# A change to a kernel

A Trainium2 kernel in raw Bass. Each change is traced through the code before it is run; then its result is given, and at the end why.

## The inputs

From the reference program:

~~~python
D_MODEL = 1024
BATCH = 1
SEQ = 256
DEPTH = 2
GRID_W = 64
CTX_LEN = 256
MIX_WIDTH = D_MODEL
RWKV_WIDTH = MIX_WIDTH // 2
CONV_WIDTH = MIX_WIDTH - RWKV_WIDTH
HEAD_SIZE = 64
RWKV_HEADS = RWKV_WIDTH // HEAD_SIZE
DECAY_LORA = 64
ICLR_LORA = 64
GATE_LORA = 128
CONV_K = 3
D_FF = 7 * D_MODEL // 2
N_EXPERTS = 8
TOP_K = 2
N_DENSE = (DEPTH + 1) // 2
N_MOE = DEPTH // 2
DN_ALPHA = (2 * DEPTH) ** 0.25
DN_BETA = (8 * DEPTH) ** -0.25
LN_EPS = 1e-5
GN_EPS = 64e-5
NORM_EPS = 1e-12
PROJ_SIZES = (RWKV_WIDTH, RWKV_WIDTH, RWKV_WIDTH, 2 * DECAY_LORA, 2 * ICLR_LORA, GATE_LORA, CONV_WIDTH, CONV_WIDTH, CONV_WIDTH)
PROJ_COLS = sum(PROJ_SIZES)
SPLIT_IDX = tuple(sum(PROJ_SIZES[:i + 1]) for i in range(len(PROJ_SIZES) - 1))
VALUE_GROUPS = (2, 8)
kernel_name = "hybrid_rwkv7_shortconv_moe_deepnorm_dit"
~~~

The reference program's inputs, by name, type and shape:

~~~text
x: float32 [1, 256, 1024]
c: float32 [1, 1024]
ctx: float32 [1, 256, 1024]
c_ctx: float32 [1024]
w_mod: float32 [2, 1024, 6144]
b_mod: float32 [2, 6144]
w_in: float32 [2, 1024, 3456]
rk_w0: float32 [2, 2, 512]
rk_w2: float32 [2, 2, 64, 512]
rk_a0: float32 [2, 2, 512]
rk_a2: float32 [2, 2, 64, 512]
rk_kk: float32 [2, 512]
rk_ka: float32 [2, 512]
rk_rk: float32 [2, 8, 64]
rk_g2: float32 [2, 128, 512]
rk_lnx_g: float32 [2, 512]
rk_lnx_b: float32 [2, 512]
conv_w: float32 [2, 3, 512]
w_out: float32 [2, 1024, 1024]
ln1_g: float32 [2, 1024]
ln1_b: float32 [2, 1024]
ln2_g: float32 [2, 1024]
ln2_b: float32 [2, 1024]
ffn_w1: float32 [1, 1024, 3584]
ffn_w3: float32 [1, 1024, 3584]
ffn_w2: float32 [1, 3584, 1024]
router_w: float32 [1, 1024, 8]
router_b: float32 [1, 8]
moe_w1: float32 [1, 8, 1024, 3584]
moe_w3: float32 [1, 8, 1024, 3584]
moe_w2: float32 [1, 8, 3584, 1024]
~~~

## The kernel

This version passes the check below. Parts that the changes do not touch are left out, as marked.

~~~python
import concourse.bass as bass
from concourse import mybir
from contextlib import ExitStack
def hybrid_kernel(nc, x, c, ctx, c_ctx, w_mod, b_mod, w_in, rk_w0, rk_w2, rk_a0, rk_a2, rk_kk, rk_ka, rk_rk, rk_g2,
                  rk_lnx_g, rk_lnx_b, conv_w, w_out, ln1_g, ln1_b, ln2_g, ln2_b, ffn_w1, ffn_w3, ffn_w2,
                  router_w, router_b, moe_w1, moe_w3, moe_w2, out):
    fp32 = mybir.dt.float32
    i32 = mybir.dt.int32
    f32r = mybir.dt.float32r
    ALU = mybir.AluOpType
    ACT = mybir.ActivationFunctionType
    AX = mybir.AxisListType
    P = 128
    L = w_mod.shape[0]
    D = x.shape[2]
    KD = D // P
    TC, TL = ctx.shape[1], x.shape[1]
    T = TC + TL
# ... lines 19 to 22 left out
    NT = T // P
    GRID = 64
    FF = ffn_w1.shape[2]
    NE = moe_w1.shape[1]
# ... lines 27 to 30 left out
    UNIT = 2048
    MRING = 7
    MUNIT = 4096
    SLOTS = 96
    CHUNKS = [(c, min(1024, FF - c)) for c in range(0, FF, 1024)]
    BIG = 1.0e6
    es = ExitStack()
    with es:
        def sb(name, shape, dt=fp32):
            return es.enter_context(nc.sbuf_tensor(name, shape, dt))
        sems = {}
        def sem(name):
            if name not in sems:
                sems[name] = es.enter_context(nc.semaphore(name))
            return sems[name]
        def wait(eng, name, value):
            if isinstance(value, int) and value <= 0:
# ... lines 48 to 53 stand in the diff
        tri_c = sb("tri_c", [P, 4, HS])
        above = sb("above", [P, P])
        ident_c = sb("ident_c", [P, HS])
# ... lines 57 to 61 left out
        mc = sb("mc", [P, L, 2, 6 * KD])
# ... lines 63 to 69 left out
        at = 0
# ... lines 71 to 79 left out
        o_hb = o_x + 2 * NP * NT * (P + 1)
        o_mix = o_hb + KD * T
# ... lines 82 to 89 left out
        def area(off, *dims):
            n = 1
            for d in dims:
                n *= d
            assert off + n <= SIZE, (off, n)
            v = arena[:, off:off + n]
            if len(dims) == 1:
                return v
            names = "abcdef"[:len(dims)]
            return v.rearrange(f"p ({' '.join(names)}) -> p {' '.join(names)}", **dict(zip(names, dims)))
# ... lines 100 to 102 left out
        X = area(o_x, KD, T)
# ... lines 104 to 163 left out
        ps = es.enter_context(nc.psum_tensor("bank", [P, 8, 512], fp32))
        bank = [ps[:, i, :] for i in range(8)]
        def pk(b, *dims):
            names = "abcdef"[:len(dims)]
            n = 1
            for d in dims:
                n *= d
            return bank[b][:, 0:n].rearrange(f"p ({' '.join(names)}) -> p {' '.join(names)}", **dict(zip(names, dims)))
# ... lines 172 to 239 left out
        def split_hi(act, i):
# ... lines 241 to 246 left out
            act.activation(split_views(key)[0], slot_view(key), ACT.Copy).then_inc(sem("w_hi"), 1)
        def split_lo(pool, i):
            hi, lo = split_views(splits[i][0])
            pool.wait_ge(sem("w_hi"), i + 1)
            pool.tensor_tensor(lo, slot_view(splits[i][0]), hi, ALU.subtract).then_inc(sem("w_lo"), 1)
# ... lines 252 to 268 left out
        def half(i):
            return slice(HS * i, HS * i + HS)
        def blk(i):
            return slice(32 * i, 32 * i + 32)
# ... lines 273 to 295 left out
        NI = NE + TL * 2 // SLOTS
        NC = len(CHUNKS)
        rw = sb("rw", [P, KD, NE])
        rb = sb("rb", [P, NE])
        o_m = o_ring + 14 * UNIT
        table_at = [o_m + 5888]
        def table(*dims):
            n = 1
            for d in dims:
                n *= d
            v = area(table_at[0], *dims)
            table_at[0] += n
            return v
        logit = table(2, NE)
        top_v = table(2, 8)
        top_i = table(2, 8).bitcast(mybir.dt.uint32)
        top_f = table(2, 8)
# ... lines 313 to 339 stand in the diff
            return MUNIT // (D if kind == "w2" else CHUNKS[s][1])
        def units_of(kind, s):
            n = (CHUNKS[s][1] if kind == "w2" else D) // P // unit_rows((kind, s, 0))
            return [(kind, s, part) for part in range(n)]
        order = []
        for s in range(NC):
# ... lines 346 to 348 left out
        order += units_of("w2", NC - 1)
# ... lines 350 to 364 left out
        def moe_sp(sp):
            def load(e, i, j):
                kind, s, part = order[j]
                r0, n = P * unit_rows(order[j]) * part, P * unit_rows(order[j])
                if kind == "w2":
                    w, rows, cols = moe_w2, slice(CHUNKS[s][0] + r0, CHUNKS[s][0] + r0 + n), slice(0, D)
                else:
                    w, rows, cols = moe_w1 if kind == "w1" else moe_w3, slice(r0, r0 + n), \
                        slice(CHUNKS[s][0], CHUNKS[s][0] + CHUNKS[s][1])
                src = w[0][bass.ds(e, 1)][0, rows, cols] if e is not None else w[0, 0, rows, cols]
                if i is not None:
                    sp.wait_ge(sem("m_unit"), NU * i + (j - MRING + 1))
                    sp.sem_inc(sem("m_turn"), 1)
                sp.dma_start(moe_slot(j), src.rearrange("(k p) n -> p k n", p=P)) \
                  .then_inc(sem(f"slot{j % MRING}"), 16)
            sp.wait_ge(sem("out_mm"), KD * L)
            for j in range(MRING):
                load(None, None, j)
            sp.wait_ge(sem("items"), 1)
            last = sp.value_load(it_i[0:1, 2 * NI:2 * NI + 1], min_val=NE - 1, max_val=NI - 1)
            with sp.Fori(0, last) as i:
                e = sp.value_load(it_i[0:1, bass.ds(i, 1)], min_val=0, max_val=NE - 1)
                for j in range(MRING, NU):
                    load(e, i, j)
                e1_ = sp.value_load(it_i[0:1, bass.ds(i + 1, 1)], min_val=0, max_val=NE - 1)
                for j in range(MRING):
                    load(e1_, i + 1, j)
# ... lines 392 to 397 stand in the diff
                    act.wait_ge(sem("xtkT"), 2 * t + h + 1)
# ... lines 399 to 404 stand in the diff
                    act.activation(XG[:, 4 * r:4 * r + 4, :], pk(r, 4, SLOTS), ACT.Copy).then_inc(sem("m_xg"), 1)
            def gate_rows(i, s):
                act.wait_ge(sem("m_tr"), NC * i + s + 1)
                src, n = turned(4, s)
                act.activation(GT[:, 0:n], src, ACT.Copy).then_inc(sem("m_gt"), 1)
            def item(i, more):
                for s in range(NC):
                    act.wait_ge(sem("m_unit"), NU * i + place[units_of("w1", s)[-1]] + 1)
                    act.wait_ge(sem("m_g"), NC * i + s + 1)
                    for src, cols in spans(0, s):
                        ins = act.activation(SGM[:, cols], src, ACT.Sigmoid)
# ... lines 416 to 435 stand in the diff
                    n = 2 * t + h
                    act.wait_ge(sem("outT"), n + 1)
                    ins = act.activation(OUTT[:, t, 512 * h:512 * h + 512], bank[n][:], ACT.Copy)
            ins.then_inc(sem("fin"), 1)
        def moe_dve(dve, ln_dve, modulate, link):
            modulate(1, 3, 3, 4, (1,), ("ln_x", 2 * KD), False)
# ... lines 442 to 455 stand in the diff
            dve.wait_ge(sem("router_mm"), 1)
            dve.wait_ge(sem("router_load"), 32)
            link(tt(logit, pk(0, 2, NE), rb[:, None, :].to_broadcast([P, 2, NE]), ALU.add))
# ... lines 459 to 462 left out
            tt(gw[:, 0, :], top_v[:, :, 1], top_v[:, :, 0], ALU.subtract).then_inc(sem("gate_d"), 1)
            for n in range(2):
                for t in range(2):
                    link(ts(one_hot[:, n, t], io[:, 0:NE], top_f[:, t, n:n + 1], None, ALU.is_equal))
            tt(chosen, one_hot[:, 0], one_hot[:, 1], ALU.add).then_inc(sem("chosen"), 1)
            dve.wait_ge(sem("rank_mm"), 1)
# ... lines 469 to 552 stand in the diff
            mm = nc.tensor.matmul
            pe.wait_ge(sem("router_load"), 32)
            pe.wait_ge(sem("h_ready"), 4 * KD)
            for t in range(2):
                for k in range(KD):
                    ins = mm(pk(0, 2, NE)[:, t], HB[:, k, TC + P * t:TC + P * (t + 1)], rw[:, k, :], start=(k == 0),
                             stop=(k == KD - 1))
            ins.then_inc(sem("router_mm"), 1)
            for t in range(2):
                for h in range(2):
                    wait(pe, "xtk", 2 * t + h - 1)
                    for k in range(4):
                        ins = nc.tensor.transpose(bank[1 + h][:, k * P:(k + 1) * P],
                                                  HB[:, 4 * h + k, TC + P * t:TC + P * (t + 1)], ident)
                    ins.then_inc(sem("xtkT"), 1)
            pe.wait_ge(sem("chosen"), 1)
            ps = pk(3, 3, NE)
            mm(ps[:, 0], above[:], chosen[:, 0], start=True, stop=True)
            mm(ps[:, 1], above[:], chosen[:, 1], start=True, stop=False)
# ... lines 572 to 603 stand in the diff
                        mm(bank[b][64 * h + 32 * c:64 * h + 32 * c + 32, 0:n // 2], xa[:, 32 * c:32 * c + 32],
                           w[:, n // 2 * h:n // 2 * (h + 1)], start=first, stop=last)
                for q in range(4):
                    ins = mm(bank[b + 1][blk(q), 0:n // 4], xb, w[:, n // 4 * q:n // 4 * (q + 1)], start=first, stop=last)
# ... lines 608 to 611 left out
            def hidden(i, kind, s):
                pe.wait_ge(sem("m_s" if kind == "w1" else "m_g"), NC * i + s + 1)
                k = 0
                for u in units_of(kind, s):
                    wait_slot(i, place[u])
                    for r in range(unit_rows(u)):
                        ins = tiled(0 if kind == "w1" else 2, CHUNKS[s][1], XG[:, k, 0:NS_A], XG[:, k, NS_A:SLOTS],
                                    moe_slot(place[u])[:, r], k == 0, k == KD - 1)
                        k += 1
# ... lines 621 to 632 stand in the diff
                ins.then_inc(sem("m_tr"), 1)
            def down(i, s):
                pe.wait_ge(sem("m_gt"), NC * i + s + 1 + 1)
                if s == 0:
                    pe.wait_ge(sem("m_ys"), i + 1)
# ... lines 638 to 640 left out
                for u in units_of("w2", s):
                    wait_slot(i, place[u])
                    for r in range(unit_rows(u)):
                        h, q = f // na, f // nb
                        ins = tiled(6, D, GT[:, f % na, NS_A * h:NS_A * h + NS_A], GT[:, na + f % nb, NS_B * q:NS_B * q + NS_B],
                                    moe_slot(place[u])[:, r], s == 0 and f == 0, s == NC - 1 and f == n // P - 1)
                        f += 1
                    ins.then_inc(sem("m_unit"), 1)
            def item(i, more):
                pe.wait_ge(sem("m_xg"), 2 * i + 2)
                for s in range(NC):
# ... lines 652 to 670 stand in the diff
                if more:
                    gather(i + 1)
                down(i, NC - 1)
            gather(0)
            pe.wait_ge(sem("items"), 1)
            last = pe.value_load(it_i[0:1, 2 * NI:2 * NI + 1], min_val=NE - 1, max_val=NI - 1)
# ... lines 677 to 684 stand in the diff
                    n = 2 * t + h
                    for k in range(4):
                        if t == 0:
                            pe.wait_ge(sem("ln_x"), 3 * KD + 4 * h + k + 1)
                        ins = nc.tensor.transpose(bank[n][:, k * P:(k + 1) * P], X[:, 4 * h + k, TC + P * t:TC + P * (t + 1)],
                                                  ident)
# ... lines 691 to 693 left out
        def _(sp):
            for i, (src, nk, nm, _) in enumerate(units):
                if i >= RING:
                    for free in units[i - RING][3]:
                        wait(sp, *free)
                for l in range(L):
                    if i == index[("out", l, 0)]:
                        sp.wait_ge(sem("y_done"), YTOT[l])
                        sp.wait_ge(sem("state_done"), UTOT[l])
                key = [k for k, v in index.items() if v == i][0]
                sp.dma_start(slot_view(key), src).then_inc(sem(f"slot{i % RING}"), 16)
            moe_sp(sp)
            sp.wait_ge(sem("fin"), 1)
            sp.dma_start(out[0].rearrange("(t p) d -> p t d", p=P), area(o_mix, 2, D)).then_inc(sem("out_dma"), 16)
            sp.wait_ge(sem("out_dma"), 16)
        @block.gpsimd
        def _(pool):
            pc = [0]
            def link(ins):
                pc[0] += 1
                ins.then_inc(sem("pool_chain"), 1)
                pool.wait_ge(sem("pool_chain"), pc[0])
# ... lines 716 to 736 left out
            for i, (base, cm, st) in enumerate(((-1, -1, 1), (-1, 1, -1), (0, -1, 1), (0, 1, -1))):
                v = tri[:, i, :]
                link(nc.gpsimd.memset(v, 1.0))
                ins = nc.gpsimd.affine_select(out=v, in_=v, compare_op=ALU.is_ge, fill=0.0, base=base,
# ... lines 741 to 743 left out
            for i in range(2):
                link(nc.gpsimd.tensor_copy(tri_c[half(i)], tri[half(i), :, half(i)]))
            for d in range(2):
                for i in range(2):
                    link(nc.gpsimd.tensor_tensor(level_c[half(i), d], level[half(i), :, half(i)],
                                                 tri[half(i), d:d + 1, half(i)].to_broadcast([HS, 6, HS]), ALU.mult))
            pool.sem_inc(sem("consts"), 1)
            for l in range(L):
                wait(pool, *(("xT", KD) if l == 0 else ("mix_lo", KD * l)))
                nc.gpsimd.memset(w2z, 0.0).then_inc(sem("zeroed"), 1)
                for u in range((NCT + 1) // 2):
                    split_lo(pool, split_of["in", l, u])
                pool.wait_ge(sem("q_in"), l + 1)
                nc.gpsimd.tensor_tensor(Qflat, Qflat, qm[:].unsqueeze(2).to_broadcast([P, 2 * NP * NT, P + 1]),
                                        ALU.subtract).then_inc(sem("q_done"), 1)
# ... lines 759 to 763 left out
                for st in range(8):
                    d, cn = st // 4, 8 * l + st
                    for k in range(6):
                        for q in range(2):
# ... lines 768 to 776 left out
                            nc.gpsimd.tensor_tensor(w["LM"][:, k], w["LC"],
                                                    level_c[:, d, k, None].to_broadcast([P, 4, HS]), ALU.mult) \
# ... lines 779 to 783 left out
                for i, k in enumerate(list(range(NP, KD)) + list(range(NP))):
                    if i == NP:
                        split_lo(pool, split_of["out", l, 0])
                    pool.wait_ge(sem("mix_hi"), KD * l + i + 1)
                    nc.gpsimd.tensor_tensor(HL[k][:, rtok], MIX[:, k, rtok], HH[k][:, rtok], ALU.subtract) \
                        .then_inc(sem("mix_lo"), 1)
                for i in range(split_of["out", l, 0] + 1, split_of["in", 1, 0] if l == 0 else len(splits)):
# ... lines 791 to 796 stand in the diff
                if l:
                    wait(act, "par_T", l)
                srcs = [(b_mod[l], "b_mod"), (rk_w0[l], "w0"), (rk_a0[l], "a0"), (rk_kk[l], "kk"), (rk_ka[l], "ka"),
# ... lines 800 to 812 left out
            act.dma_start(xrows[:, 0:TC // P, :], ctx[0].rearrange("(t p) d -> p t d", p=P)).then_inc(sem("x_load"), 16)
            act.dma_start(xrows[:, TC // P:NT, :], x[0].rearrange("(t p) d -> p t d", p=P)).then_inc(sem("x_load"), 16)
# ... lines 815 to 817 left out
            for k in range(KD):
                act.wait_ge(sem("xT"), k + 1)
                act.activation(X[:, k, :], bank[k % 4][:], ACT.Copy).then_inc(sem("xT_act"), 1)
            def mod_rows(m):
                wait(act, "mod_mm", 8 + KD * m)
                wait(act, "mod_T", m)
                act.activation(mrow[:], bank[mod_bank[m]][:], ACT.Copy).then_inc(sem("mod_rows"), 1)
            def ln_act(n, tok, l, g, b):
                for k in range(KD):
# ... lines 827 to 829 left out
                    act.activation(SQ[:, k % 2, tok], X[:, k, tok], ACT.Square).then_inc(sem("ln_sq"), 1)
# ... lines 831 to 836 left out
            def hi_parts(n):
                for k in range(KD):
                    act.wait_ge(sem("h_ready"), KD * n + k + 1)
                    act.activation(HH[k][:, :], HT[:, k % 2], ACT.Copy).then_inc(sem("h_hi"), 1)
            mod_rows(0)
            for l in range(L):
# ... lines 843 to 849 left out
                for ct in range(NCT):
# ... lines 851 to 864 left out
                    if ct == 2:
                        act.wait_ge(sem("xa"), 2 * l + 1)
                        act.dma_start(x_store, X).then_inc(sem("x_out"), 16)
# ... lines 868 to 906 left out
                def corner(st, q):
# ... lines 908 to 912 left out
                    act.activation(lc, sc[:, :, :, 0:HS], ACT.Copy).then_inc(sem("act_lc"), 1)
                def turned(st, q):
                    cn = 8 * l + st
                    act.wait_ge(sem("pe_tk"), 2 * cn + q + 1)
                    act.activation(wk[q]["BK"][cn % 2], pk(4 * q + 3, 4, P), ACT.Copy).then_inc(sem("act_tab"), 1)
                def product(st, k):
                    cn = 8 * l + st
                    for q in range(2):
                        act.wait_ge(sem("pe_x"), (5 * cn + k - 1) * 2 + q + 1)
                        act.activation(wk[q]["XT"], ps[:, 4 * q:4 * q + 2, 0:2 * P], ACT.Copy).then_inc(sem("act_xs"), 1)
                def z_in(st, z, q):
                    act.wait_ge(sem("pe_zi"), 4 * (8 * l + st) + 2 * z + q + 1)
                    act.activation(wk[q]["ZI"], ps[:, 4 * q + 2:4 * q + 4, 2 * P:3 * P], ACT.Copy).then_inc(sem("act_zi"), 1)
                def z_out(st, z, q):
                    i = z if st < 4 else 1 - z
                    act.wait_ge(sem("pe_z"), 4 * (8 * l + st) + 2 * z + q + 1)
                    act.activation(wk[q]["ZS"][half(i)].rearrange("s h p n -> s h (p n)"),
                                   ps[half(i), 4 * q + 2:4 * q + 4, 3 * P:4 * P], ACT.Copy).then_inc(sem("act_z"), 1)
                def turned_last(st, q):
                    act.wait_ge(sem("pe_tt"), 2 * (8 * l + st) + q + 1)
                    act.activation(wk[q]["TF"], ps[:, 4 * q:4 * q + 2, P:2 * P], ACT.Copy).then_inc(sem("act_t5"), 1)
# ... lines 934 to 936 left out
                for t in range(NT):
                    act.wait_ge(sem("vT"), NT * l + t + 1)
                    act.activation(VTK[:, t], pk(t, NP, P), ACT.Copy).then_inc(sem("vtok"), 1)
# ... lines 940 to 944 left out
                for st in range(8):
# ... lines 946 to 956 left out
                    elif st == 6:
                        act.wait_ge(sem("x_out"), 16 * (l + 1))
                        act.wait_ge(sem("ex"), 8 * (l + 1))
                        act.dma_start(X, x_store).then_inc(sem("x_in"), 16)
                    if st == 7:
                        act.wait_ge(sem("conv"), NP * (l + 1))
                        for k in range(NP, KD):
                            act.activation(HH[k][:, LTOK(l)], MIX[:, k, LTOK(l)], ACT.Copy).then_inc(sem("mix_hi"), 1)
# ... lines 965 to 998 left out
                for k in range(NP):
                    act.wait_ge(sem("mix"), NP * l + k + 1)
                    act.activation(HH[k][:, rtok], MIX[:, k, rtok], ACT.Copy).then_inc(sem("mix_hi"), 1)
# ... lines 1002 to 1004 left out
                if l == 0:
                    s0 = split_of[("w1", 0, 0)]
                    split_hi(act, s0)
                    split_hi(act, s0 + 1)
                ln_act(2 * l, LTOK(l), l, "ln1g", "ln1b")
                if l == 0:
                    hi_parts(1)
                    NG = FF // 256
                    for j, ((kind, _, g), _) in enumerate(splits[s0:s0 + 3 * NG]):
                        if kind == "w1":
                            for f in (2 * g, 2 * g + 1):
                                act.wait_ge(sem("ffn_h1"), f + 1)
# ... lines 1017 to 1020 left out
                        elif kind == "w3":
                            for f in (2 * g, 2 * g + 1):
                                act.wait_ge(sem("ffn_g"), f + 1)
                                wait(act, "ffn_y", KD * (g - 1))
                                act.activation(GH[f % 4], FP[:, f % 2], ACT.Copy).then_inc(sem("ffn_ghi"), 1)
# ... lines 1026 to 1032 left out
        def _(dve):
            ch = [0]
            def link(ins):
                ch[0] += 1
                ins.then_inc(sem("dve_chain"), 1)
                dve.wait_ge(sem("dve_chain"), ch[0])
# ... lines 1039 to 1044 left out
            def params(l):
                dve.wait_ge(sem("par_T"), l + 1)
                link(nc.vector.tensor_copy(par[:, l, :], bank[4][:, 0:P]))
                nc.vector.tensor_scalar(one_ka[:, l, :], par[:, l, COLS["ka"]:COLS["ka"] + NP], -1.0, 1.0,
                                        ALU.mult, ALU.add).then_inc(sem("par"), 1)
# ... lines 1050 to 1070 left out
            def h_lo(n, k):
                dve.wait_ge(sem("h_hi"), KD * n + k + 1)
                nc.vector.tensor_tensor(HL[k][:, :], HT[:, k % 2], HH[k][:, :], ALU.subtract).then_inc(sem("h_lo"), 1)
            def modulate(l, n, shift, scale, streams, first, cut_):
# ... lines 1075 to 1091 left out
                nc.vector.tensor_scalar(X[:, :, tok], X[:, :, tok], ALPHA, None, ALU.mult).then_inc(sem("xa"), 1)
            def ln_dve(n, tok):
# ... lines 1094 to 1098 left out
                nc.vector.tensor_scalar(RSTD[:, tok], bank[5][:, tok], LN_EPS, None, ALU.add).then_inc(sem("ln_ve"), 1)
# ... lines 1100 to 1102 left out
                for k in range(KD):
                    nc.vector.tensor_tensor(X[:, k, tok], X[:, k, tok], RSTD[:, tok], ALU.mult).then_inc(sem("ln_norm"), 1)
            mod_cols(0)
            dve.wait_ge(sem("consts"), 2)
            for l in range(L):
# ... lines 1108 to 1110 left out
                def conv(j):
                    stt = nc.vector.scalar_tensor_tensor
# ... lines 1113 to 1115 left out
                    rows = [(m[:, TC:T].rearrange("p (r w) -> p r w", w=GRID),
# ... lines 1117 to 1125 left out
                for ct in range(NCT):
# ... lines 1127 to 1137 left out
                    if 0 <= ct - 16 < 2 * NP:
# ... lines 1139 to 1146 left out
                        if i == 2 * NP - 1:
# ... lines 1148 to 1150 left out
                            nc.vector.tensor_tensor(qt[:], Qflat[:, :, P], qm[:], ALU.subtract).then_inc(sem("q_in"), 1)
# ... lines 1152 to 1186 left out
                dve.sem_inc(sem("prep_done"), 1)
# ... lines 1188 to 1227 left out
                        nc.vector.tensor_tensor(wk[q]["T"][cn % 2], wk[q]["T"][cn % 2],
                                                ident_c[:, None].to_broadcast([P, 4, HS]), ALU.add) \
                            .then_inc(sem("dve_t0"), 1)
                def level_t(st, k):
                    cn = 8 * l + st
                    for q in range(2):
# ... lines 1234 to 1241 left out
                        nc.vector.tensor_tensor(t_, t_, u_, ALU.add).then_inc(sem("dve_t"), 1)
# ... lines 1243 to 1327 left out
                for j in range(NP):
                    dve.wait_ge(sem("gn_mm"), NP * l + j + 1)
                    nc.vector.scalar_tensor_tensor(out=Y[:, j, rtok], in0=bank[j % 2][:, rtok], scalar=-1.0 / HS,
                                                   in1=Y[:, j, rtok], op0=ALU.mult, op1=ALU.add).then_inc(sem("gn_d"), 1)
# ... lines 1332 to 1360 left out
                if l == 0:
                    modulate(0, 1, 3, 4, (0, 1), ("ln_x", 0), True)
                    def acc(g):
                        for m in range(KD):
# ... lines 1365 to 1368 left out
                            else:
                                if m == 0:
                                    wait(dve, "ffn_acc", KD * g)
                                nc.vector.tensor_tensor(FACC[:, m], FACC[:, m], src, ALU.add).then_inc(sem("ffn_acc"), 1)
# ... lines 1373 to 1406 left out
        def _(pe):
            mm, mm_t = nc.tensor.matmul, nc.tensor.transpose
            pe.wait_ge(sem("consts"), 1)
            pe.wait_ge(sem("c_load"), 32)
            nc.tensor.transpose(bank[5][:, 0:2 * KD], crow, ident[0:2 * KD, 0:2 * KD]).then_inc(sem("c_T"), 1)
            wait(pe, "par_load", 13 * 16)
            nc.tensor.transpose(bank[4][:, 0:P], par_rows, ident).then_inc(sem("par_T"), 1)
            pe.wait_ge(sem("x_load"), 32)
            for k in range(KD):
# ... lines 1416 to 1418 left out
                ins.then_inc(sem("xT"), 1)
            pe.wait_ge(sem("par"), 1)
            wait(pe, "par_load", 2 * 13 * 16)
            nc.tensor.transpose(bank[4][:, 0:P], par_rows, ident).then_inc(sem("par_T"), 1)
            def mod_first():
                pe.wait_ge(sem("c_silu"), 1)
                for u in range(8):
# ... lines 1426 to 1428 left out
                    q, half = u % 4, u // 4
# ... lines 1430 to 1463 left out
            for l in range(L):
                n_act = 5 * NP + 3
                for ct in range(NCT):
# ... lines 1467 to 1469 left out
                    tok, col = CTOK(l, ct), slice((ct % 2) * P, (ct % 2 + 1) * P)
# ... lines 1471 to 1481 left out
                    if (ct - 10) % 3 == 0 and 0 <= (ct - 10) // 3 < NP:
# ... lines 1483 to 1486 left out
                        mm(bank[4 + j % 2][:], heads, tmp_k(j), start=True, stop=True).then_inc(sem("kk_mm"), 1)
# ... lines 1488 to 1706 left out
                for j in range(NP):
                    if j >= 2:
                        wait(pe, "gn_d", NP * l + j - 1)
                    mm(bank[j % 2][:, rtok], heads, Y[:, j, rtok], start=True, stop=True).then_inc(sem("gn_mm"), 1)
                for j in range(NP):
# ... lines 1712 to 1714 left out
                    mm(bank[2 + j % 2][:, rtok], heads, RSQ[:, j, rtok], start=True, stop=True).then_inc(sem("gn_vmm"), 1)
# ... lines 1716 to 1728 left out
                for ct in range(KD):
# ... lines 1730 to 1732 left out
                    col = slice((ct % 2) * P, (ct % 2 + 1) * P)
                    if ct >= 4:
                        wait(pe, "z", 2 * KD * l + ct - 3)
                    for i in range(KD):
                        k = (NP + i) % KD
                        if ct == 0:
                            pe.wait_ge(sem("mix_lo"), KD * l + i + 1)
# ... lines 1740 to 1743 left out
                if l == 0:
                    NG = FF // 256
                    s0 = split_of[("w1", 0, 0)]
                    for key, _ in splits[s0:s0 + 3 * NG]:
# ... lines 1748 to 1750 left out
                        if kind == "w2":
                            wait(pe, "ffn_glo", 2 * g + 2)
                            for m in range(KD):
                                wait(pe, "ffn_acc", KD * g + m - 2)
                                col = slice(m * P, (m + 1) * P)
# ... lines 1756 to 1761 left out
                        for f in (2 * g, 2 * g + 1):
                            wait(pe, "ffn_s" if kind == "w1" else "ffn_g", f - 1)
                            col = slice((f % 2) * P, (f % 2 + 1) * P)
# ... lines 1765 to 1794 left out
~~~

## The check

Each version is built for the chip and then run in the instruction-level simulator with its race detector on. The run must end, and the outputs must be finite and agree with the reference within bounds. A version can fail by a data race, a semaphore race, a deadlock, NaN or inf, wrong values, a read of memory that it has not written, or a refusal by the build. The simulator fills memory that was never written with NaN and refuses most reads of bytes that still belong to an earlier tile. The race detector takes semaphore waits and drains, with what follows from them, as order. Queue order serves between TensorE's matmuls and transposes, except in the row-tile case below; on another engine it does not order a compute instruction's write after an earlier compute instruction's read, whatever the distance. It also counts as data races, when nothing orders them, two engines on one PSUM bank and 32-partition quadrant, reads included; two matmuls from different row tiles of one tiling mode into one bank and quadrant; and two Pool instructions in which different Q7 cores both read or both write the same 16 partitions, the cores being counted from each operand's start partition. A wait on an engine's compute instruction covers its earlier compute instructions. Most reads of SBUF or PSUM bytes last written under another tensor's name are refused, padding included.

## Change 1, to the kernel above

~~~diff
--- before.py
+++ after.py
@@ -48,6 +48,9 @@
                 return
             eng.wait_ge(sem(name), value)
         x_store = nc.dram_tensor("x_store", [P, KD, T], fp32).ap()
+        n_slots = (NE + TL * 2 // SLOTS) * SLOTS
+        slot_x = nc.dram_tensor("slot_x", [n_slots, D], fp32).ap()
+        slot_y = nc.dram_tensor("slot_y", [n_slots, D], fp32).ap()
         mean_w = sb("mean_w", [P, P])
         keep = sb("keep", [P, 3, P])
         ident, heads, ones_t = keep[:, 0, :], keep[:, 1, :], keep[:, 2, :]
@@ -313,27 +316,25 @@
         one_hot = table(2, 2, NE)
         gw = table(4, 2)
         chosen = table(2, NE)
-        gate = table(2, NE)
-        rank = table(3, 2, NE)
+        rank = table(2, NE)
+        slot_f = table(4)
+        slot_i = table(4).bitcast(i32)
         io_i = table(P).bitcast(i32)
         io = table(P)
-        io_slot = table(2 * P)
-        it_n = table(4, NE)[0:1]
+        it_n = table(4, NE)
         it_ge = table(2, NI, NE)[0:1]
         it_f = table(4, NI)[0:1]
         it_i = table(3 * NI)[0:1].bitcast(i32)
         XTK = area(o_mix, 2, D)
-        FA = area(o_mix + 2048, KD, TL)
-        OUTT = area(o_mix, 2, D)
+        OUTT = area(o_hb, 2, D)
         NS_A, NS_B = 64, 32
         GSM = area(o_m, 768)
         SGM = area(o_m + 768, 768)
         GT = area(o_m + 1536, 6, P)
         YS = area(o_m + 2304, 768)
         XG = area(o_m + 3072, KD, SLOTS)
-        SEL = area(o_m + 3840, 2, 2 * P)
-        SG = area(o_m + 4352, 2, 2 * P)
-        SGT = area(o_m + 4864, 2 * TL)
+        XR = area(o_m + 3840, D)[0:SLOTS]
+        YG = area(o_mix, 2, 2, D)
         assert o_ring + MRING * MUNIT <= o_m and table_at[0] <= o_ln, (table_at, o_ln)
         def unit_rows(u):
             kind, s, _ = u
@@ -392,6 +393,18 @@
             e = sp.value_load(it_i[0:1, bass.ds(last, 1)], min_val=0, max_val=NE - 1)
             for j in range(MRING, NU):
                 load(e, last, j)
+        def moe_pool(pool):
+            pool.wait_ge(sem("slots"), 1)
+            pool.wait_ge(sem("xtk"), 4)
+            for n in range(2):
+                for t in range(2):
+                    at = bass.IndirectOffsetOnAxis(ap=slot_i[:, 2 * n + t:2 * n + t + 1], axis=0)
+                    nc.gpsimd.indirect_dma_start(slot_x, at, XTK[:, t], None).then_inc(sem("slot_x"), 16)
+            pool.wait_ge(sem("slot_y"), 1)
+            for t in range(2):
+                for n in range(2):
+                    at = bass.IndirectOffsetOnAxis(ap=slot_i[:, 2 * n + t:2 * n + t + 1], axis=0)
+                    nc.gpsimd.indirect_dma_start(YG[:, n, t], None, slot_y, at).then_inc(sem(f"tok_y{t}"), 16)
         def moe_act(act, ln_act):
             for t in range(2):
                 for h in range(2):
@@ -399,6 +412,15 @@
                     act.activation(XTK[:, t, 512 * h:512 * h + 512], bank[1 + h][:], ACT.Copy).then_inc(sem("xtk"), 1)
             act.wait_ge(sem("gate_d"), 1)
             act.activation(gw[:, 1, :], gw[:, 0, :], ACT.Exp).then_inc(sem("gate_e"), 1)
+            def rows(i):
+                act.dma_start(XR, slot_x.rearrange("(i s) d -> i s d", s=SLOTS)[bass.ds(i, 1)][0]).then_inc(sem("m_xr"), 16)
+            def results(i):
+                y = slot_y.rearrange("(i s) d -> i s d", s=SLOTS)[bass.ds(i, 1)][0]
+                for h in range(2):
+                    act.dma_start(y[0:NS_A, 512 * h:512 * h + 512], YS[NS_A * h:NS_A * h + NS_A, 0:512]) \
+                       .then_inc(sem("m_yo"), 16)
+                for q in range(4):
+                    act.dma_start(y[NS_A:SLOTS, 256 * q:256 * q + 256], YS[blk(q), 512:768]).then_inc(sem("m_yo"), 16)
             def gather(i):
                 for r in range(2):
                     act.wait_ge(sem("m_ga"), 2 * i + r + 1)
@@ -416,20 +438,28 @@
                     ins.then_inc(sem("m_sig"), 1)
                     if s:
                         gate_rows(i, s - 1)
-                    if s == 2:
-                        act.wait_ge(sem("m_sgT"), i + 1 + 1)
-                        act.activation(SGT, bank[4][:], ACT.Copy).then_inc(sem("m_sgt"), 1)
+                    if s == 1 and more:
+                        rows(i + 1)
                 gate_rows(i, NC - 1)
                 if more:
                     gather(i + 1)
                 act.wait_ge(sem("m_unit"), NU * i + NU)
+                act.wait_ge(sem("m_yo"), 96 * i + 1)
                 act.activation(YS, ps[:, 6:8, :].rearrange("p b n -> p (b n)")[:, 0:768], ACT.Copy).then_inc(sem("m_ys"), 1)
+                act.wait_ge(sem("m_ys"), i + 1 + 1)
+                results(i)
+            act.sem_inc(sem("m_yo"), 1)
+            act.sem_inc(sem("m_ys"), 1)
+            act.wait_ge(sem("slot_x"), 64)
+            act.dma_start(XR, slot_x[0:SLOTS]).then_inc(sem("m_xr"), 16)
             gather(0)
             act.wait_ge(sem("items"), 1)
             last = act.value_load(it_i[0:1, 2 * NI:2 * NI + 1], min_val=NE - 1, max_val=NI - 1)
             with act.Fori(0, last) as i:
                 item(i, True)
             item(last, False)
+            act.wait_ge(sem("m_yo"), 96 * last + 97)
+            act.sem_inc(sem("slot_y"), 1)
             ln_act(3, slice(TC, T), 1, "ln2g", "ln2b")
             for t in range(2):
                 for h in range(2):
@@ -442,14 +472,6 @@
             tt, ts = nc.vector.tensor_tensor, nc.vector.tensor_scalar
             dve.wait_ge(sem("iota"), 1)
             link(nc.vector.tensor_copy(io, io_i))
-            nc.vector.tensor_copy(io_slot[:, 0:P].rearrange("p (a n) -> p a n", a=2),
-                                  io[:, None, 0:NS_A].to_broadcast([P, 2, NS_A]))
-            nc.vector.tensor_copy(io_slot[:, P:2 * P].rearrange("p (a n) -> p a n", a=4),
-                                  io[:, None, NS_A:SLOTS].to_broadcast([P, 4, NS_B])).then_inc(sem("iota"), 1)
-            dve.wait_ge(sem("iota"), 2)
-            nc.vector.memset(FA[:], 0.0).then_inc(sem("m_fa"), 1)
-            nc.vector.memset(YS, 0.0).then_inc(sem("m_ys"), 1)
-            nc.vector.memset(SGT, 0.0).then_inc(sem("m_sgt"), 1)
             dve.sem_inc(sem("m_s"), 1)
             dve.sem_inc(sem("m_g"), 1)
             dve.sem_inc(sem("m_gt"), 1)
@@ -469,84 +491,58 @@
             dve.wait_ge(sem("chosen"), 1)
             stt = nc.vector.scalar_tensor_tensor
             ps = pk(3, 3, NE)
-            link(stt(out=rank[:, 0], in0=ps[:, 0:2], scalar=1.0, in1=chosen, op0=ALU.add, op1=ALU.mult))
-            link(ts(rank[:, 1], rank[:, 0], -1.0 - SLOTS, None, ALU.add))
-            link(ts(rank[:, 2], rank[:, 0], -1.0 - 2 * SLOTS, None, ALU.add))
-            link(ts(rank[:, 0], rank[:, 0], -1.0, None, ALU.add))
-            for t in range(2):
-                ins = ts(SEL[:, t], io_slot, rank[:, 0, t, 0:1], None, ALU.is_equal)
-            ins.then_inc(sem("m_sel"), 1)
+            link(stt(out=rank, in0=ps[:, 0:2], scalar=1.0, in1=chosen, op0=ALU.add, op1=ALU.mult))
+            link(ts(it_n[:, 0], ps[:, 2], float(SLOTS), 1.0, ALU.is_gt, ALU.add))
+            link(stt(out=it_n[:, 0], in0=ps[:, 2], scalar=float(2 * SLOTS), in1=it_n[:, 0], op0=ALU.is_gt, op1=ALU.add))
+            link(nc.vector.tensor_tensor_scan(it_n[:, 1], ones_t[:, 0:NE], it_n[:, 0], 0.0, ALU.mult, ALU.add))
+            link(tt(it_n[:, 2], it_n[:, 1], it_n[:, 0], ALU.subtract))
+            link(ts(it_n[:, 2], it_n[:, 2], float(SLOTS), -1.0, ALU.mult, ALU.add))
+            link(tt(rank, rank, it_n[:, 2:3, :].to_broadcast([P, 2, NE]), ALU.add))
+            for n in range(2):
+                link(tt(one_hot[:, n], one_hot[:, n], rank, ALU.mult))
+            link(nc.vector.tensor_reduce(out=slot_f, in_=one_hot.rearrange("p n t e -> p (n t) e"), axis=AX.X, op=ALU.add))
+            nc.vector.tensor_copy(slot_i, slot_f).then_inc(sem("slots"), 1)
             dve.wait_ge(sem("gate_e"), 1)
             link(ts(gw[:, 2, :], gw[:, 1, :], 1.0, None, ALU.add))
             link(nc.vector.reciprocal(gw[:, 2, :], gw[:, 2, :]))
             link(tt(gw[:, 3, :], gw[:, 1, :], gw[:, 2, :], ALU.mult))
-            link(tt(gate, one_hot[:, 0], gw[:, 2, :].unsqueeze(2).to_broadcast([P, 2, NE]), ALU.mult))
-            link(tt(one_hot[:, 1], one_hot[:, 1], gw[:, 3, :].unsqueeze(2).to_broadcast([P, 2, NE]), ALU.mult))
-            link(tt(gate, gate, one_hot[:, 1], ALU.add))
-            link(ts(it_n[:, 0], ps[0:1, 2], float(SLOTS), 1.0, ALU.is_gt, ALU.add))
-            link(stt(out=it_n[:, 0], in0=ps[0:1, 2], scalar=float(2 * SLOTS), in1=it_n[:, 0], op0=ALU.is_gt, op1=ALU.add))
-            link(nc.vector.tensor_tensor_scan(it_n[:, 1], ones_t[0:1, 0:NE], it_n[:, 0], 0.0, ALU.mult, ALU.add))
             link(tt(it_ge[:, 0], io[0:1, 0:NI].unsqueeze(2).to_broadcast([1, NI, NE]),
-                    it_n[:, 1:2, :].to_broadcast([1, NI, NE]), ALU.is_ge))
-            link(tt(it_ge[:, 1], it_ge[:, 0], it_n[:, 0:1, :].to_broadcast([1, NI, NE]), ALU.mult))
+                    it_n[0:1, 1:2, :].to_broadcast([1, NI, NE]), ALU.is_ge))
+            link(tt(it_ge[:, 1], it_ge[:, 0], it_n[0:1, 0:1, :].to_broadcast([1, NI, NE]), ALU.mult))
             link(nc.vector.tensor_reduce(out=it_f[:, 0], in_=it_ge[:, 0], axis=AX.X, op=ALU.add))
             link(nc.vector.tensor_reduce(out=it_f[:, 1], in_=it_ge[:, 1], axis=AX.X, op=ALU.add))
             link(ts(it_f[:, 0], it_f[:, 0], float(NE - 1), None, ALU.min))
             link(tt(it_f[:, 1], io[0:1, 0:NI], it_f[:, 1], ALU.subtract))
             link(ts(it_f[:, 1], it_f[:, 1], 2.0, None, ALU.min))
             link(stt(out=it_f[:, 2], in0=it_f[:, 1], scalar=float(2 * NE), in1=it_f[:, 0], op0=ALU.mult, op1=ALU.add))
-            link(ts(it_f[:, 3], it_n[:, 1, NE - 1:NE].to_broadcast([1, NI]), -1.0, None, ALU.add))
+            link(ts(it_f[:, 3], it_n[0:1, 1, NE - 1:NE].to_broadcast([1, NI]), -1.0, None, ALU.add))
             link(nc.vector.tensor_copy(it_i[:, 0:NI], it_f[:, 0]))
             link(nc.vector.tensor_copy(it_i[:, NI:2 * NI], it_f[:, 2]))
             nc.vector.tensor_copy(it_i[:, 2 * NI:3 * NI], it_f[:, 3]).then_inc(sem("items"), 1)
             dve.wait_ge(sem("items"), 1)
-            dve.wait_ge(sem("xtk"), 4)
-            rank_f = rank.rearrange("p b t e -> p (b t e)")
-            gate_f = gate.rearrange("p t e -> p (t e)")
-            def select(i):
-                col = dve.value_load(it_i[0:1, bass.ds(i + NI, 1)], min_val=0, max_val=5 * NE - 1)
-                for t in range(2):
-                    ins = ts(SEL[:, t], io_slot, rank_f[:, bass.ds(col + NE * t, 1)], None, ALU.is_equal)
-                ins.then_inc(sem("m_sel"), 1)
-            def weigh(i):
-                e = dve.value_load(it_i[0:1, bass.ds(i, 1)], min_val=0, max_val=NE - 1)
-                dve.wait_ge(sem("m_sel"), i + 1)
-                for t in range(2):
-                    ins = ts(SG[:, t], SEL[:, t], gate_f[:, bass.ds(e + NE * t, 1)], None, ALU.mult)
-                ins.then_inc(sem("m_sg"), 1)
-            def scatter_add(i, half):
-                for r in (2 * half, 2 * half + 1):
-                    m = (0, 4, 2, 6)[r]
-                    dve.wait_ge(sem("m_sc"), 4 * i + r + 1)
-                    tt(FA[:, m:m + 2], FA[:, m:m + 2], pk(4 + r % 2, 2, TL), ALU.add).then_inc(sem("m_fa"), 1)
-            def item(i, more):
-                dve.wait_ge(sem("m_sgT"), i + 1)
-                weigh(i)
+            def item(i):
                 for s in range(NC):
                     dve.wait_ge(sem("m_sig"), NC * i + s + 1)
                     for src, cols in spans(0, s):
                         ins = tt(SGM[:, cols], SGM[:, cols], src, ALU.mult)
                     ins.then_inc(sem("m_s"), 1)
-                    if s == 0:
-                        scatter_add(i, 0)
                     dve.wait_ge(sem("m_unit"), NU * i + place[units_of("w3", s)[-1]] + 1)
                     dve.wait_ge(sem("m_s"), NC * i + s + 1 + 1)
                     for src, cols in spans(2, s):
                         ins = tt(GSM[:, cols], SGM[:, cols], src, ALU.mult)
                     ins.then_inc(sem("m_g"), 1)
-                    if s == 0:
-                        scatter_add(i, 1)
-                    if s == 1 and more:
-                        select(i + 1)
             last = dve.value_load(it_i[0:1, 2 * NI:2 * NI + 1], min_val=NE - 1, max_val=NI - 1)
             with dve.Fori(0, last) as i:
-                item(i, True)
-            item(last, False)
-            scatter_add(last + 1, 0)
-            scatter_add(last + 1, 1)
-            dve.wait_ge(sem("m_fa"), 4 * last + 8 + 1)
+                item(i)
+            item(last)
+            for t in range(2):
+                dve.wait_ge(sem(f"tok_y{t}"), 32)
+                link(ts(YG[:, 0, t], YG[:, 0, t], gw[:, 2, t:t + 1], None, ALU.mult))
+                stt(out=YG[:, 0, t], in0=YG[:, 1, t], scalar=gw[:, 3, t:t + 1], in1=YG[:, 0, t], op0=ALU.mult, op1=ALU.add) \
+                    .then_inc(sem("m_fa"), 1)
             for m in range(KD):
-                stt(out=X[:, m, TC:T], in0=FA[:, m], scalar=mc[:, 1, 1, 5 * KD + m:5 * KD + m + 1],
+                dve.wait_ge(sem("m_sc"), m // 2 + 1)
+                stt(out=X[:, m, TC:T], in0=pk(m // 2, 2, TL)[:, m % 2], scalar=mc[:, 1, 1, 5 * KD + m:5 * KD + m + 1],
                     in1=X[:, m, TC:T], op0=ALU.mult, op1=ALU.add).then_inc(sem("z"), 1)
             ln_dve(3, slice(TC, T))
         def moe_pe(pe, ln_pe):
@@ -572,32 +568,13 @@
             mm(ps[:, 1], ones_t, chosen[:, 0], start=False, stop=True)
             mm(ps[:, 2], ones_t, chosen[:, 0], start=True, stop=False)
             mm(ps[:, 2], ones_t, chosen[:, 1], start=False, stop=True).then_inc(sem("rank_mm"), 1)
-            pe.wait_ge(sem("xtk"), 4)
-            pe.sem_inc(sem("m_sgT"), 1)
             def gather(i):
-                pe.wait_ge(sem("m_sel"), i + 1)
+                pe.wait_ge(sem("m_xr"), 16 * (i + 1))
                 for r in range(2):
                     for k in range(4):
-                        for t in range(2):
-                            ins = mm(pk(r, 4, SLOTS)[:, k], XTK[:, t, (4 * r + k) * P:(4 * r + k + 1) * P],
-                                     SEL[:, t, NS_A:NS_A + SLOTS], start=(t == 0), stop=(t == 1))
+                        c = (4 * r + k) * P
+                        ins = nc.tensor.transpose(pk(r, 4, SLOTS)[:, k], XR[:, c:c + P], ident[0:SLOTS, 0:SLOTS])
                     ins.then_inc(sem("m_ga"), 1)
-            def scatter(i, half):
-                if half == 0:
-                    pe.wait_ge(sem("m_ys"), i + 1)
-                    pe.wait_ge(sem("m_sgt"), i + 1)
-                    pe.wait_ge(sem("m_gt"), NC * i + 1)
-                else:
-                    pe.wait_ge(sem("m_fa"), 4 * i + 2 + 1)
-                for k in range(2):
-                    for b in range(2):
-                        rows, c = slice(64 * b, 64 * b + 64), P * (2 * half + k)
-                        mm(pk(4 + b, 2, TL)[:, k], YS[rows, c:c + P], SGT[rows, 0:TL], start=True, stop=False)
-                    for b in range(2):
-                        rows, c = blk(2 * b + half), 512 + P * k
-                        ins = mm(pk(4 + b, 2, TL)[:, k], YS[rows, c:c + P], SGT[rows, TL:2 * TL], start=False, stop=True)
-                        if k:
-                            ins.then_inc(sem("m_sc"), 1)
             def tiled(b, n, xa, xb, w, first, last):
                 for h in range(2):
                     for c in range(2):
@@ -621,12 +598,7 @@
                     ins.then_inc(sem("m_unit"), 1)
             def turn(i, s):
                 pe.wait_ge(sem("m_g"), NC * i + s + 1 + 1)
-                if s == 0:
-                    pe.wait_ge(sem("m_fa"), 4 * i + 4 + 1)
-                else:
-                    pe.wait_ge(sem("m_gt"), NC * i + s + 1)
-                if s == 2:
-                    pe.wait_ge(sem("m_sgt"), i + 1 + 1)
+                pe.wait_ge(sem("m_gt"), NC * i + s + 1)
                 dst, n = turned(4, s)
                 for f in range(n):
                     ins = nc.tensor.transpose(dst[:, f], GSM[:, f * P:(f + 1) * P], ident)
@@ -652,19 +624,7 @@
                     hidden(i, "w1", s)
                     if s:
                         turn(i, s - 1)
-                    else:
-                        scatter(i, 0)
                     hidden(i, "w3", s)
-                    if s == 0:
-                        scatter(i, 1)
-                    if s == 2:
-                        pe.wait_ge(sem("m_sg"), i + 1)
-                        pe.wait_ge(sem("m_gt"), NC * i + 2 + 1)
-                        for f in range(2):
-                            for t in range(2):
-                                ins = nc.tensor.transpose(bank[4][:, TL * f + t * P:TL * f + (t + 1) * P],
-                                                          SG[:, t, f * P:(f + 1) * P], ident)
-                        ins.then_inc(sem("m_sgT"), 1)
                     if s:
                         down(i, s - 1)
                 turn(i, NC - 1)
@@ -677,8 +637,13 @@
             with pe.Fori(0, last) as i:
                 item(i, True)
             item(last, False)
-            scatter(last + 1, 0)
-            scatter(last + 1, 1)
+            for m in range(KD):
+                for t in range(2):
+                    pe.wait_ge(sem("m_fa"), t + 1)
+                    ins = nc.tensor.transpose(pk(m // 2, 2, TL)[:, m % 2, t * P:(t + 1) * P], YG[:, 0, t, m * P:(m + 1) * P],
+                                              ident)
+                if m % 2:
+                    ins.then_inc(sem("m_sc"), 1)
             ln_pe(3, slice(TC, T))
             for t in range(2):
                 for h in range(2):
@@ -791,6 +756,7 @@
                     split_lo(pool, i)
             pool.wait_ge(sem("mix"), NP * L)
             nc.gpsimd.iota(io_i, [[1, P]], base=0, channel_multiplier=0).then_inc(sem("iota"), 1)
+            moe_pool(pool)
         @block.scalar
         def _(act):
             def load_params(l):
~~~

### Trace

1. Hunks in order.
- Line 48: DRAM scratch `slot_x` and `slot_y`, [n_slots, 1024]. NE = 8 and TL*2//96 = 5, so 13*96 = 1248 rows.
- Tables: `gate` and `io_slot` go; `rank` becomes (2, NE); `slot_f` and `slot_i` arrive; `it_n` spans all partitions. `OUTT` moves from `o_mix` to `o_hb`. `FA`, `SEL`, `SG`, `SGT` go; `XR` (o_m + 3840, 96 partitions) and `YG` (o_mix, 4096 words) arrive.
- `moe_pool`: four indirect scatters, four indirect gathers; semaphores slots, slot_x, slot_y, tok_y0, tok_y1.
- `moe_act`: `rows`, `results`; m_xr, m_yo, and m_ys seeding.
- `moe_dve`: slot arithmetic, no per-item selection, final weighting in `YG`, m_sc read from banks 0 to 3.
- `moe_pe`: `gather` becomes transposes of `XR`; `scatter` is gone; final transposes into banks 0 to 3.
- Pool calls `moe_pool` after iota.

2. Slot numbers. `rank = (ps + 1) * chosen`; `it_n[:,0]` is 1, 2 or 3 by the expert's count; the scan gives a running sum; `it_n[:,2] = (cum - n)*96 - 1`. The first token of expert 0 has rank 1, base -1, so slot 0. If expert 0 holds 100 tokens it has 2 items, so expert 1 starts at 192. Extra items over 8 are at most floor(512/96) = 5, so 13 items suffice. Multiplying by `one_hot` and reducing over e leaves one value per (n, t), matching column `2 * n + t` of `slot_i`. These indices are integers and unique, which the Trainium skill's DMA page demands of a scatter (indices unique within one DMA). The link chain orders each step, and the last copy increments slots.

3. Could the scatters read `XTK` early? `pool.wait_ge(sem("xtk"), 4)` covers the four ACT copies. `slot_i` is covered by slots >= 1. ACT waits slot_x >= 64, the full 4*16, before the first load of `XR`. Closed.

4. Padding rows. Only 512 of 1248 rows of `slot_x` are written, yet `act.dma_start(XR, slot_x[0:SLOTS])` loads whole 96-row items. Is the padding harmful? Those rows carry whatever the scratch holds, NaN if the fill covers DRAM. In `gather` each row turns into a column of `XG`; if the transpose moves data, a bad slot stays in its column. Then `XG` is stationary, so slot s affects only output row s, and `turn` and `down` keep it per slot. `slot_y` rows of padding are never gathered. The final result stays clean provided the transpose does not sum NaN times zero and the unwritten DRAM read is tolerated. This remains open as a possible E or G; no printed line fills the rows.

5. `XR` reuse. `rows(i + 1)` is issued at s == 1 of item i. ACT's `gather(i)` earlier waited m_ga for 2i + 2, raised by PE's last transposes of `XR` for i. PE waits m_xr 16*(i+1): 16 for the first, 32 after `rows(1)`, and only one load is in flight. For the last item `more` is false and nothing is loaded. Counts agree.

6. `YS` and m_yo. Seed 1; six DMAs add 96 per item. Item 0 waits 1, item 1 waits 97, item `last` waits 96*last + 1; afterwards 96*last + 97. Each is the full total issued so far, so partial completions cannot satisfy it. m_ys: seed 1, item i makes it i + 2, and `act.wait_ge(sem("m_ys"), i + 1 + 1)` precedes `results`. PE `down` at s == 0 waits i + 1, the previous evacuation. Layout: `YS[64h:64h+64, 0:512]` goes to columns 512h, `YS[blk(q), 512:768]` to 256q, agreeing with `tiled`.

7. Removed waits. `turn` at s == 0 now waits m_gt NC*i + 1: seed 1 plus NC per item, so the previous item's GT copies are done. m_sel, m_sg, m_sgT and m_sgt vanish with their waiters in the printed lines. No deadlock shows.

8. `YG` overlays `XTK`. Its writes follow slot_y, which ACT raises after slot_x >= 64, so the scatters have finished reading. Each tok_y{t} wait is 32, two DMAs of 16. `link` orders the multiply before the fused add. PE waits m_fa 1 and 2 (per t) and transposes into banks 0 to 3. Their former readers (DVE's SGM and GSM products, ACT's sigmoid and XG copies among them) come before m_fa: DVE by its own earlier work, ACT through slot_y. DVE reads bank m//2 after m_sc m//2 + 1, while PE is in the next bank. No collision.

9. Operands. The transpose of `XR[:, c:c+P]` is [96, 128] with a 96 by 96 identity, giving 128 by 96, four of which are 384 fp32 in one bank. Indirect DMA comes from gpsimd, the engine the skill names for it. DVE reads one PSUM input at a time in the new `stt` calls that read PSUM (`ps` with `chosen`, `ps` with `it_n`, and `pk(m // 2, 2, TL)` with `X`). Legal.

10. `OUTT = area(o_hb, 2, D)`. Who reads it? ACT writes `act.activation(OUTT[:, t, 512 * h:512 * h + 512], bank[n][:], ACT.Copy)`, then fin. SP, in the printed kernel, does `sp.dma_start(out[0].rearrange("(t p) d -> p t d", p=P), area(o_mix, 2, D))`. It names the area itself, not `OUTT`, and no hunk touches it. Before the change both were at `o_mix`; now `o_mix = o_hb + KD * T`, with KD*T = 4096 words between them, and `OUTT` covers only 2048 words from o_hb. They do not overlap.

11. What does SP then send? The first 2048 words at `o_mix` are `YG[:, 0, t, :]`, last written by the DVE `stt` that raises m_fa: g0*y0 + g1*y1 per token. That is the bare MoE output, without the mc factor, the ALPHA*x residual, or the last LayerNorm. The shape [P, 2, 1024] fits, so the build has no objection. The read is ordered: m_fa, m_sc, z, ln_x, final transposes, outT, fin. Thus no race. The bytes are finite if the gathered rows are finite.

12. Weighing. The stale `area(o_mix, 2, D)` is certain on every schedule and yields a finite tensor of wrong content. Earlier in time stands only the open matter of padding rows in `slot_x`, which might be reported as NaN or an unwritten read. Unordered scatters to disjoint rows are a lesser doubt. The forecast is that the run ends and the output disagrees with the reference.

Verdict before the run: it gives wrong values (chance of passing: 3 in 100).

### Result

The version produced NaN or inf.

~~~text
NonfiniteError: slot_x has 61440 nan elements, 62.5%
~~~

## Trying a fix

Step 4 left this open. The message's 61440 NaNs, 62.5%, are 60 of the 96 rows of `slot_x[0:SLOTS]`, which no scatter writes. Finite rows must precede the scatters; unused `slot_y` rows get the same. Step 10's stale SP source needs mending too.

~~~diff
--- before.py
+++ after.py
@@ -395,4 +395,11 @@
                 load(e, last, j)
         def moe_pool(pool):
+            fills = 0
+            for dst in (slot_x, slot_y):
+                for r in range(0, n_slots, TL):
+                    n = min(TL, n_slots - r)
+                    pool.dma_start(dst[r:r + n, :], x[0, 0:n, :]).then_inc(sem("slot_fill"), 16)
+                    fills += 16
+            pool.wait_ge(sem("slot_fill"), fills)
             pool.wait_ge(sem("slots"), 1)
             pool.wait_ge(sem("xtk"), 4)
@@ -670,5 +677,5 @@
             moe_sp(sp)
             sp.wait_ge(sem("fin"), 1)
-            sp.dma_start(out[0].rearrange("(t p) d -> p t d", p=P), area(o_mix, 2, D)).then_inc(sem("out_dma"), 16)
+            sp.dma_start(out[0].rearrange("(t p) d -> p t d", p=P), OUTT).then_inc(sem("out_dma"), 16)
             sp.wait_ge(sem("out_dma"), 16)
         @block.gpsimd
~~~

Every scratch row holds finite input data before the scatters. The wait for all ten fills, 160, orders scatters and, through `slot_x`, the loads and result stores. Padding stays in its own slots. SP now sends `OUTT`. New risks are the DRAM-to-DRAM copies and left-out users of `o_hb`; the indirect gathers and the final weighting have not yet run. A pass is more likely than not. Chance of passing: 77 in 100.

The patched version passed the check.

The run passes: the message is gone, and finite, agreeing outputs bear out `OUTT` as SP's source; it was not run on a chip. The patch cures the fault: `slot_x` rows are defined before the first load, at the price of ten extra copies and a Pool wait. The `slot_y` fill was not tested alone; the gathers take only rows that `results` writes. That the failing read was `slot_x[0:SLOTS]` is only likely, since each load in `rows` also takes 96 rows.

## Why change 1 failed

The rule is the check's: memory never written is filled with NaN, and a DMA that loads it as float, as here, fails a version. Before the change `gather` multiplied `XTK` by `SEL`, both written in full, so an empty slot was computed and never read from DRAM. The second rule is that a buffer's reader must move with its writer; `OUTT` and SP's source formerly shared `o_mix`.

On a chip, unfilled padding is whatever DRAM held. Results of padded slots are never gathered, but the Trainium skill's TensorE page describes a transpose as `in.T @ identity`, so whether NaN in one row would spoil other slots is unclear (not run).

The trace in hindsight. Step 4 found the place: "no printed line fills the rows". It then left the matter "open as a possible E or G", on the proviso that "the unwritten DRAM read is tolerated". The check as printed answers that proviso. Step 12 therefore ranked a certain event as an open one, although it admitted that this came earlier in time, and its forecast that the run ends with a disagreeing output was false. Step 2's own item count decides it: 8 items at least make 768 rows loaded against 512 written, so some loaded item must hold unwritten rows, whatever the routing.

Step 4's claim that a bad slot "stays in its column" was also left conditional on how a transpose treats NaN, for `XR` in `gather`, and the like question for `GSM` in `turn` was never raised.

Steps 10 and 11 named a second fault, `area(o_mix, 2, D)` sent after `OUTT` moved. No run showed it alone: the first stopped earlier, and in the patched version SP sends `OUTT`.

To carry over. When a change routes rows through a padded scratch buffer and loads whole blocks, compare rows written with rows loaded; if the loads are larger, find the line that initialises the rest before it is loaded, even when the padding's results are discarded.
